# A change to a kernel

A Trainium2 kernel in Tile for eight cores. Each change is traced through the code before it is run; then its result is given, and at the end why.

## The inputs

From the reference program:

~~~python
D_MODEL = 1024
BATCH = 1
SEQ = 2048
DEPTH = 1
CHUNK = 64
QBLOCK = 128
EPS = 1e-6
NEG_INF = -1e30
DA_HEADS = 4
DA_QK_DIM = 64
DA_V_DIM = 128
DA_WIDTH = DA_HEADS * DA_V_DIM
GDN_HEADS = 4
GDN_K_DIM = 128
GDN_V_DIM = 128
GDN_WIDTH = GDN_HEADS * GDN_V_DIM
CONV_K = 4
GDN_CONV_DIM = 2 * GDN_HEADS * GDN_K_DIM + GDN_HEADS * GDN_V_DIM
N_BRANCH = 2
N_GROUPS = 4
EXPERTS_PER_GROUP = 8
N_EXPERTS = N_GROUPS * EXPERTS_PER_GROUP
TOP_K = 2
D_EXPERT = 512
MOE_BLOCK = 128
IN_SPLITS = [DA_HEADS * 2 * DA_QK_DIM, DA_HEADS * 2 * DA_QK_DIM, DA_HEADS * DA_V_DIM,
             GDN_HEADS * GDN_K_DIM, GDN_HEADS * GDN_K_DIM, GDN_HEADS * GDN_V_DIM, GDN_HEADS * GDN_V_DIM,
             GDN_HEADS, GDN_HEADS, N_BRANCH * D_MODEL]
D_IN = sum(IN_SPLITS)
kernel_name = 'hybrid_diffattn_gdn_hmoe_adaln'
~~~

The reference program's inputs, by name, type and shape, before any split over the cores:

~~~text
x: bfloat16 [1, 2048, 1024]
c: bfloat16 [1, 1024]
w_ada: bfloat16 [1, 1024, 6144]
b_ada: bfloat16 [1, 6144]
norm1_gain: bfloat16 [1, 1024]
w_in: bfloat16 [1, 1024, 5640]
da_q_norm: bfloat16 [1, 64]
da_k_norm: bfloat16 [1, 64]
da_lambda_q1: bfloat16 [1, 64]
da_lambda_k1: bfloat16 [1, 64]
da_lambda_q2: bfloat16 [1, 64]
da_lambda_k2: bfloat16 [1, 64]
da_out_norm: bfloat16 [1, 128]
gdn_conv: bfloat16 [1, 4, 1536]
gdn_a_log: bfloat16 [1, 4]
gdn_dt_bias: bfloat16 [1, 4]
gdn_out_norm: bfloat16 [1, 128]
w_branch_a: bfloat16 [1, 512, 1024]
w_branch_b: bfloat16 [1, 512, 1024]
w_out: bfloat16 [1, 1024, 1024]
norm2_gain: bfloat16 [1, 1024]
w_group: bfloat16 [1, 1024, 4]
b_group: bfloat16 [1, 4]
w_router: bfloat16 [1, 1024, 32]
b_router: bfloat16 [1, 32]
w1: bfloat16 [1, 32, 1024, 512]
w3: bfloat16 [1, 32, 1024, 512]
w2: bfloat16 [1, 32, 512, 1024]
~~~

## The kernel

This version passes the check below. Parts that the changes do not touch are left out, as marked.

~~~python
import math
import numpy as np
import ml_dtypes
import concourse.bass as bass
from concourse import mybir
from concourse.kernels.custom_comms import mesh
F = mybir.dt.float32
H = mybir.dt.float16
FR = mybir.dt.float32r
B = mybir.dt.bfloat16
I32 = mybir.dt.int32
U32 = mybir.dt.uint32
ACT = mybir.ActivationFunctionType
OP = mybir.AluOpType
AX = mybir.AxisListType
G8 = [list(range(8))]
EPS = 1e-6
def input_shard_spec():
    c8 = ("core_a", "core_b", "hbm")
    return {"w_ada": (None, None, c8), "b_ada": (None, c8)}
def _consts():
    i = np.arange(128)
# ... lines 23 to 55 left out
    for r in range(8):
        misc[r, :, 0] = 0.0 if r == 0 else 1.0
        for j in range(4):
            misc[r, :, 1 + j] = r + 8 * j
# ... lines 60 to 63 left out
def kernel(tc, ins, outs):
    nc = tc.nc
    dbg = {o.name: o for o in outs[1:]}
    V, S, T, P = nc.vector, nc.scalar, nc.tensor, nc.gpsimd
# ... lines 68 to 78 left out
    with es:
        pc = es.enter_context(tc.sbuf_pool(name="pc", bufs=1))
        ps = es.enter_context(tc.psum_pool(name="ps", bufs=1))
        def psum(shape, dt=F, tag="mm", name="pst"):
            return ps.tile(shape, dt, tag=tag, bufs={"mm": 3, "tp": 2, "at": 3}[tag], name=name)
        rows = pc.tile([96, 128], B, name="rows")
# ... lines 85 to 90 left out
        csb = pc.tile([128, 1280], B, name="csb")
        nc.sync.dma_start(csb[:, 0:128], d_cb[:, 0:128])
        wada = pm.tile([128, 8, 768], B, name="wada")
# ... lines 94 to 96 left out
        xo = pc.tile([128, 2, 1024], B, name="xo")
        xh = pm.tile([8, 1024], B, name="xh")
# ... lines 99 to 102 left out
        misc = pc.tile([128, 8], F, name="misc")
        nc.sync.dma_start(misc[:], d_misc[bass.ds(pid, 1), :, :].rearrange("o p f -> p (o f)"))
        cst = pc.tile([128, 642], F, name="cst")
# ... lines 106 to 111 left out
        ident_ = pc.tile([128, 128], F, name="ident_")
        V.tensor_copy(ident_[:], csb[:, 0:128])
        ident = ident_[:]
        identb = csb[:, 0:128]
        identr = pc.tile([128, 128], FR, name="identr")
        V.tensor_copy(identr[:], identb)
        identh = pc.tile([128, 128], H, name="identh")
        V.tensor_copy(identh[:], identb)
        ones2r = pc.tile([128, 2], FR, name="ones2r")
        V.memset(ones2r[:].bitcast(F), 1.0)
        half2r = pc.tile([128, 2], FR, name="half2r")
        V.memset(half2r[:].bitcast(F), 0.0)
        V.memset(half2r[0:64, 0:1].bitcast(F), 1.0)
        V.memset(half2r[64:128, 1:2].bitcast(F), 1.0)
        negh = pc.tile([128, 1], F, name="negh")
        V.memset(negh[:], -0.5)
        def rsq(dst, src, eps):
            V.tensor_scalar(dst, src, eps, None, OP.add)
            P.tensor_tensor(dst, dst, negh[0:dst.shape[0], :].to_broadcast(list(dst.shape)), OP.pow)
        cols = pc.tile([128, 96], F, name="cols")
        pcol = psum([128, 96], B, tag="tp")
        T.transpose(pcol[:, 0:22], rows[0:22, :], identb[0:22, 0:22])
        V.tensor_copy(cols[:, 0:22], pcol[:, 0:22])
        pcol = psum([128, 96], B, tag="tp")
        T.transpose(pcol[:], rows[:], identb[0:96, 0:96])
        V.tensor_copy(cols[:, 22:96], pcol[:, 22:96])
        conv_c = lambda t, j: cols[:, 30 + t * 12 + j:31 + t * 12 + j]
        V.tensor_scalar(cols[:, 78:79], cols[:, 78:79], 0.8, None, OP.mult)
        V.tensor_scalar(cols[:, 79:80], cols[:, 79:80], 0.5, None, OP.mult)
        V.tensor_scalar(cols[64:128, 80:81], cols[64:128, 80:81], 8.0, None, OP.mult)
        modc = pc.tile([128, 48], F, name="modc")
        th = pm.tile([128, 8], F, name="th")
        S.activation(th[:], cols[:, 0:8], ACT.Tanh, scale=0.5)
        sc = pm.tile([128, 8], F, name="sc")
        V.scalar_tensor_tensor(sc[:], th[:], 1.0, cols[:, 0:8], OP.add, OP.mult)
        V.tensor_scalar(sc[:], sc[:], 0.5, None, OP.mult)
        s2 = pm.tile([128, 8, 2], B, name="s2")
# ... lines 149 to 154 left out
        m6 = pm.tile([128, 6], F, name="m6")
        m12 = pm.tile([128, 12], F, name="m12")
        V.tensor_copy(m12[:], pmod[:])
        mv = m12[:].rearrange("p (j t) -> p j t", t=2)
        V.tensor_tensor(m6[:], mv[:, :, 0], mv[:, :, 1], OP.add)
        V.tensor_tensor(m6[:], m6[:], cols[:, 8:14], OP.add)
        m8 = pc.tile([128, 8, 6], F, name="m8")
        mesh.tile_mesh_allgather_device(tc, m8[:], m6[:], "R P F -> S P R F", replica_groups=G8)
        V.tensor_copy(modc[:], m8[:].rearrange("p r j -> p (r j)"))
        dta = pc.tile([128, 2], B, name="dta")
        lt = pc.tile([128, 4, 64], B, name="lt")
        A1 = pc.tile([128, 8], F, name="A1")
        V.scalar_tensor_tensor(A1[:], modc[:, 8:16], 1.0, cols[:, 14:22], OP.add, OP.mult)
        V.tensor_scalar(A1[:], A1[:], 32.0, None, OP.mult)
        A2 = pc.tile([128, 8], F, name="A2")
        es_r = ExitStack()
        recv = es_r.enter_context(tc.sbuf_pool(name="recv", bufs=1))
        RA = recv.tile([97, 8, 512], FR, name="RA")
        RV = recv.tile([128, 8, 260], H, name="RV")
        RB = recv.tile([128, 8, 512], H, name="RB")
        RG = recv.tile([128, 8, 4], F, name="RG")
        zt = pc.tile([128, 2, 512], H, name="zt")
        gt = pc.tile([128, 2, 2048], H, name="gt")
        es_w = ExitStack()
        pw = es_w.enter_context(tc.sbuf_pool(name="pw", bufs=1))
        hT = pw.tile([128, 8, 2, 132], H, name="hT")
        def xnorm(dst, src, n):
            junk = pm.tile([128, 1024], F, tag="junk", bufs=1, name="junk")
            ss = pm.tile([128, 1], F, tag="ss", bufs=3, name="ss")
            S.activation(junk[0:n, :], src, ACT.Square, accum_out=ss[0:n, :])
            rsq(ss[0:n, :], ss[0:n, :], 1024 * EPS)
            S.activation(dst, src, ACT.Copy, scale=ss[0:n, 0:1])
        xn = pm.tile([128, 2, 1024], F, name="xn")
        xhn = pm.tile([8, 1024], F, name="xhn")
        for t in range(2):
            xnorm(xn[:, t, :], xo[:, t, :], 128)
        xnorm(xhn[:], xh[:], 8)
        pth = psum([128, 8, 8], tag="at")
        for k in range(8):
            T.transpose(pth[:, k, :], xhn[:, k * 128:(k + 1) * 128], ident[0:8, 0:8])
        for k2 in range(4):
# ... lines 196 to 200 left out
            for dk in range(2):
                k = 2 * k2 + dk
                if dk:
                    V.tensor_scalar(hT[:, k, :, 4:132], pt[:, dk, :, :], A1[:, k:k + 1], modc[:, k:k + 1], OP.mult, OP.add)
                else:
                    S.activation(hT[:, k, :, 4:132], pt[:, dk, :, :], ACT.Identity, scale=A1[:, k:k + 1], bias=modc[:, k:k + 1])
        for k in range(8):
# ... lines 208 to 214 left out
        recvC = pC.tile([128, 8, 384], H, name="recvC")
        wa = pC.tile([128, 4, 1024], B, name="wa")
        wbb = pC.tile([128, 4, 1024], B, name="wbb")
        wo = pC.tile([128, 8, 1024], B, name="wo")
        es_s = ExitStack()
        psnd = es_s.enter_context(tc.sbuf_pool(name="psnd", bufs=1, side="right"))
        def load_cols(c0, n=512, hold=None):
            wf = pw.tile([128, 8, 512], B, tag="wf", bufs=5, name="wf")
            for hh in range(2):
                if hold is not None:
                    V.tensor_copy(wf[0:1, hh * 4, 0:2], hold)
                nc.sync.dma_start(wf[:, hh * 4:hh * 4 + 4, 0:n], w_in[hh * 512:(hh + 1) * 512, c0:c0 + n].rearrange("(k p) f -> p k f", p=128))
            return wf
        def tokmm(wf, n, t):
            pq = psum([128, 512], tag="mm")
            for k in range(8):
                T.matmul(pq[:, 0:n], hT[:, k, t, 4:132], wf[:, k, 0:n], start=(k == 0), stop=(k == 7))
            return pq
        def gates_z(c, wf):
            for t in range(2):
                pq = tokmm(wf, 512, t)
                tt = pw.tile([128, 512], F, tag="tz", bufs=2, name="tz")
                S.activation(tt[:], pq[:], ACT.Tanh, scale=0.5)
                if c == 4:
                    V.scalar_tensor_tensor(zt[:, t, :], tt[:], 1.0, pq[:], OP.add, OP.mult)
                else:
                    V.tensor_scalar(gt[:, t, c * 512:(c + 1) * 512], tt[:], 0.5, 0.5, OP.mult, OP.add)
        gcol = lambda c: 3072 if c == 4 else 3592 + c * 512
        sendB = psnd.tile([128, 8, 512], H, tag="send", name="sendB")
        sendG = psnd.tile([128, 8, 4], F, name="sendG")
        gv = sendG[:].rearrange("p (h t) e -> p t h e", t=2)
        for sec in range(3):
            wf = load_cols(1536 + sec * 512, hold=m8[0:1, 7, 0:2] if sec else None)
            if sec == 0:
                V.tensor_copy(cst[0:1, 0:2], m8[0:1, 7, 0:2])
                V.tensor_copy(csb[0:1, 128:130], m8[0:1, 7, 0:2])
            wg = load_cols(gcol((4, 0, 1)[sec]), hold=m8[0:1, 7, 0:2] if sec == 0 else None)
            if sec == 0:
                nc.sync.dma_start(cst[:], d_cf[:, :])
                nc.sync.dma_start(csb[:, 128:1280], d_cb[:, 128:1280])
            if sec < 2:
                psc = psum([128, 4, 2, 2], tag="tp")
            for hd in range(4):
                j = sec * 4 + hd
                pq = psum([128, 2, 132], tag="mm")
                for k in range(8):
                    T.matmul(pq[:], wf[:, k, hd * 128:(hd + 1) * 128], hT[:, k, :, :], start=(k == 0), stop=(k == 7))
                y = pw.tile([128, 2, 128], F, tag="y", bufs=3, name="y")
# ... lines 263 to 265 left out
                tt = pw.tile([128, 2, 128], F, tag="tt", bufs=3, name="tt")
                S.activation(tt[:], y[:], ACT.Tanh, scale=0.5)
                if sec < 2:
                    dst = sendB[:, 2 * hd:2 * hd + 2, sec * 128:sec * 128 + 128]
                    V.scalar_tensor_tensor(dst, tt[:], 1.0, y[:], OP.add, OP.mult)
                    sq = pw.tile([128, 2, 128], FR, tag="sq", bufs=2, name="sq")
                    P.tensor_tensor(sq[:], dst, dst, OP.mult)
                    for t in range(2):
                        T.matmul(psc[:, hd, t, :], sq[:, t, :], ones2r[:], start=True, stop=True)
                    src, c0 = [sendB[:, 2 * hd + t, 128:256] for t in range(2)], 256
                else:
                    sv = pw.tile([128, 2, 128], H, tag="sv", bufs=2, name="sv")
                    V.scalar_tensor_tensor(sv[:], tt[:], 1.0, y[:], OP.add, OP.mult)
                    src, c0 = [sv[:, t, :] for t in range(2)], 384
                if sec:
                    pt = psum([128, 2, 128], H, tag="at")
                    for t in range(2):
                        T.transpose(pt[:, t, :], src[t], identh[:])
                    S.mul(sendB[:, 2 * hd:2 * hd + 2, c0:c0 + 128], pt[:], 1.0 if sec == 1 else 0.5)
                if hd == 1:
                    gates_z((4, 0, 1)[sec], wg)
            if sec < 2:
                for t in range(2):
                    V.tensor_copy(gv[:, t, :, 2 + sec], psc[:, :, t, 0])
        wf = load_cols(3584, 8)
        for t in range(2):
            pq = tokmm(wf, 8, t)
            V.tensor_copy(gv[:, t, :, 0:2], pq[:, 0:8].rearrange("p (e h) -> p h e", e=2))
        mesh.tile_mesh_alltoall_device(tc, RG[:], sendG[:], replica_groups=G8)
        mesh.tile_mesh_alltoall_device(tc, RB[:], sendB[:], replica_groups=G8)
        sendV = psnd.tile([128, 8, 260], H, name="sendV")
        sv4 = sendV[:].rearrange("p s (t d) -> p s t d", d=130)
        V.memset(sv4[:, :, :, 128:129], 1.0)
        V.memset(sv4[:, :, :, 129:130], 0.0)
        wf = load_cols(1024)
        for t in range(2):
            pq = tokmm(wf, 512, t)
            src = pq[:].rearrange("p (h d) -> p h d", d=128)
            dst = sv4[:, :, t, 0:128].rearrange("p (h m) d -> p h m d", m=2)
            V.tensor_copy(dst[:, :, 0, :], src)
            S.copy(dst[:, :, 1, :], src)
        mesh.tile_mesh_alltoall_device(tc, RV[:], sendV[:], replica_groups=G8)
        sendQ = psnd.tile([64, 8, 512], FR, tag="send", name="sendQ")
        wqk = [load_cols(0), load_cols(512)]
        wfs = pw.tile([128, 8, 8, 2, 64], B, name="wfs")
        for qk in range(2):
            for hh in range(2):
                src_ = wqk[qk][:, hh * 4:hh * 4 + 4, :].rearrange("p k (s d) -> p k s d", d=64)
                V.tensor_copy(wfs[:, hh * 4:hh * 4 + 4, :, qk, :], src_) if qk == 0 else S.copy(wfs[:, hh * 4:hh * 4 + 4, :, qk, :], src_)
        for g in range(2):
            raw4 = pw.tile([128, 4, 256], F, tag="si4", bufs=2, name="raw4")
            psc = psum([128, 4, 2, 2], tag="tp")
            for s in range(4):
                pq = psum([128, 2, 128], tag="mm")
                for k in range(8):
                    T.matmul(pq[:], wfs[:, k, g * 4 + s, :, :].rearrange("p e d -> p (e d)"), hT[:, k, :, 4:132], start=(k == 0), stop=(k == 7))
                pqf = pq[:].rearrange("p t f -> p (t f)")
                V.tensor_copy(raw4[:, s, :], pqf)
                sq = pw.tile([128, 256], FR, tag="sq", bufs=2, name="sq")
                S.activation(sq[:], pqf, ACT.Square)
                for t in range(2):
                    T.matmul(psc[:, s, t, :], sq[:, t * 128:(t + 1) * 128], half2r[:], start=True, stop=True)
            rq = pw.tile([128, 16], F, tag="rq", bufs=2, name="rq")
            rsq(rq[:], psc[:].rearrange("p s t e -> p (s t e)"), 64 * EPS)
            rqr = pw.tile([128, 16, 64], FR, tag="rqr2", bufs=1, name="rqr2")
            P.tensor_copy(rqr[:], rq[:].unsqueeze(2).to_broadcast([128, 16, 64]))
            for s in range(4):
                pr_ = psum([128, 2, 128], tag="at")
                for t in range(2):
                    T.matmul(pr_[:, t, :], rqr[:, (s * 2 + t) * 2:(s * 2 + t) * 2 + 2, :].rearrange("p e d -> p (e d)"), identr[:], start=True, stop=True)
                prf = pr_[:].rearrange("p t f -> p (t f)")
                V.scalar_tensor_tensor(sendQ[:, g * 4 + s, 0:256], raw4[0:64, s, :], cols[0:64, 80:81], prf[0:64, :], OP.mult, OP.mult)
                V.scalar_tensor_tensor(sendQ[:, g * 4 + s, 256:512], raw4[64:128, s, :], cols[64:128, 80:81], prf[64:128, :], OP.mult, OP.mult)
        mesh.tile_mesh_alltoall_device(tc, RA[0:64, :, :], sendQ[:], replica_groups=G8)
        V.memset(RA[64:96, :, :].bitcast(F), 0.0)
        V.memset(RA[96:97, :, 256:512].bitcast(F), 1.0)
        nc.sync.dma_start(dta[:, 0:1], ins["gdn_dt_bias"][0, bass.ds(pid // 2, 1)].partition_broadcast(128))
        nc.sync.dma_start(dta[:, 1:2], ins["gdn_a_log"][0, bass.ds(pid // 2, 1)].partition_broadcast(128))
        for n, nm in enumerate(("da_lambda_q1", "da_lambda_k1", "da_lambda_q2", "da_lambda_k2")):
            nc.sync.dma_start(lt[:, n, :], ins[nm][0, :].partition_broadcast(128))
        am = recv.tile([128, 256], B, name="am")
        nc.sync.dma_start(am[:], d_cm[bass.ds(pid, 1), :, :].rearrange("o p f -> p (o f)"))
        nc.sync.dma_start(RA[64:65, :, :].rearrange("p r f -> p (r f)").bitcast(F), d_sl[bass.ds(pid, 1), :, :].rearrange("o p f -> p (o f)"))
# ... lines 349 to 352 left out
        for wt_, nm_, kk in ((wa, "w_branch_a", 4), (wbb, "w_branch_b", 4), (wo, "w_out", 8)):
            S.copy(wt_[0:1, 0, 0:2], hold)
            nc.sync.dma_start(wt_[:], ins[nm_][0].rearrange("(k p) f -> p k f", p=128))
        d_y = [nc.dram_tensor("d_y%d" % c, [2048, 512], B) for c in range(2)]
        d_yr = [nc.dram_tensor("d_yr%d" % c, [2048, 512], B) for c in range(2)]
        zr = pc.tile([128, 512], B, name="zr")
        V.memset(zr[:], 0.0)
        S.mul(zr[0:1, 0:2], hold, 0.0)
        for c in range(2):
            for hh in range(2):
                nc.sync.dma_start(d_y[c][hh * 1024:(hh + 1) * 1024, :].rearrange("(c p) f -> p c f", p=128), zr[:].unsqueeze(1).to_broadcast([128, 8, 512]))
        nlam = pc.tile([128, 1], F, name="nlam")
        with tc.sbuf_pool(name="plam", bufs=1) as pl:
            pr = pl.tile([128, 2, 64], F, name="pr")
            V.tensor_tensor(pr[:], lt[:, 0::2, :], lt[:, 1::2, :], OP.mult)
            sm = pl.tile([128, 2], F, name="sm")
            V.tensor_reduce(sm[:], pr[:], AX.X, OP.add)
            ex = pl.tile([128, 2], F, name="ex")
# ... lines 371 to 373 left out
        if "d_RA" in dbg:
            nc.sync.dma_start(dbg["d_RA"][:, :, :], RA[0:64].bitcast(F))
            nc.sync.dma_start(dbg["d_RV"][:, :, :], RV[:])
            nc.sync.dma_start(dbg["d_RB"][:, :, :], RB[:])
            nc.sync.dma_start(dbg["d_RG"][:, :, :], RG[:])
            nc.sync.dma_start(dbg["d_z"][:, :, :], zt[:])
        if "stop1" in dbg:
            return
        g2b = pc.tile([128, 1024], F, name="g2b")
        g1b = pC.tile([128, 1024], F, name="g1b")
        wr = pC.tile([128, 8, 36], B, name="wr")
        S.copy(wr[0:1, 0, 0:2], hold)
        S.copy(wr[0:1, 0, 32:34], hold)
        nc.sync.dma_start(wr[:, :, 0:32], ins["w_router"][0].rearrange("(k p) f -> p k f", p=128))
        nc.sync.dma_start(wr[:, :, 32:36], ins["w_group"][0].rearrange("(k p) f -> p k f", p=128))
        rb = pC.tile([128, 36], B, name="rb")
        nc.sync.dma_start(rb[:, 0:32], ins["b_router"][0, :].partition_broadcast(128))
        nc.sync.dma_start(rb[:, 32:36], ins["b_group"][0, :].partition_broadcast(128))
        wrf = pC.tile([128, 8, 36], F, name="wrf")
        rbf = pC.tile([128, 36], F, name="rbf")
        def prepare():
            for dst, c0 in ((g1b, 16), (g2b, 40)):
                for hh in range(2):
                    pb = psum([128, 512], tag="tp")
                    for k in range(4):
                        T.matmul(pb[:, k * 128:(k + 1) * 128], modc[:, c0 + hh * 4 + k:c0 + hh * 4 + k + 1].to_broadcast([128, 128]), ident, start=True, stop=True)
                    S.copy(dst[:, hh * 512:(hh + 1) * 512], pb[:])
            P.tensor_copy(wrf[:], wr[:])
            pb = psum([128, 36], tag="tp")
            for k in range(8):
                T.matmul(pb[:], modc[:, 24 + k:25 + k].to_broadcast([128, 128]), wrf[:, k, :], start=(k == 0), stop=(k == 7))
            V.tensor_tensor(rbf[:], pb[:], rb[:], OP.add)
            for k in range(8):
                P.tensor_scalar(wrf[:, k, :], wrf[:, k, :], A2[:, k:k + 1], None, OP.mult)
        sendC = psnd.tile([128, 8, 384], H, tag="send", name="sendC")
# ... lines 409 to 412 left out
        onesf = pg.tile([128, 128], F, name="onesf")
        V.memset(onesf[:], 1.0)
        onesh = pg.tile([128, 128], H, name="onesh")
        V.memset(onesh[:], 1.0)
        dtf = pg.tile([128, 2], F, name="dtf")
# ... lines 418 to 420 left out
        zb = pg.tile([128, 2, 8], F, name="zb")
        V.tensor_scalar(zb[:, 0, :], RG[:, :, 1], dtf[:, 0:1], None, OP.add)
        V.tensor_scalar(zb[:, 1, :], RG[:, :, 0], -1.0, None, OP.mult)
        ab = pg.tile([128, 2, 8], F, name="ab")
        S.activation(ab[:], zb[:], ACT.Abs)
        ln4 = pg.tile([128, 4, 8], F, name="ln4")
        S.activation(ln4[:, 0:2, :], ab[:], ACT.Exp, scale=-1.0)
        V.tensor_scalar(ln4[:, 0:2, :], ln4[:, 0:2, :], 1.0, None, OP.add)
        V.tensor_scalar(ln4[:, 2:4, :], RG[:, :, 2:4].rearrange("p t e -> p e t"), 4 * EPS, None, OP.add)
        S.activation(ln4[:], ln4[:], ACT.Ln)
        sp = pg.tile([128, 2, 8], F, name="sp")
        V.scalar_tensor_tensor(sp[:], zb[:], 0.0, ln4[:, 0:2, :], OP.max, OP.add)
        ggc = pg.tile([128, 8], F, name="ggc")
        V.tensor_scalar(ggc[:], sp[:, 0, :], dtf[:, 1:2], None, OP.mult)
        lnq = pg.tile([128, 8], F, name="lnq")
        V.tensor_scalar(lnq[:], ln4[:, 2, :], -0.5, -0.5 * math.log(128.0), OP.mult, OP.add)
        lnk = pg.tile([128, 8], F, name="lnk")
        V.tensor_scalar(lnk[:], ln4[:, 3, :], -0.5, None, OP.mult)
        gh = pg.tile([128, 2, 8], F, name="gh")
# ... lines 440 to 445 left out
        gcl = pg.tile([128, 16], F, name="gcl")
        gc, gl = gcl[:, 0:8], gcl[:, 8:16]
        egl = pg.tile([128, 2, 8], F, name="egl")
        V.tensor_copy(gcl[:], p1[:, 0:16])
        S.activation(egl[:].rearrange("p a t -> p (a t)"), p1[:, 16:32], ACT.Exp)
        row2 = pg.tile([128, 2, 8], F, name="row2")
        V.tensor_tensor(row2[:, 0, :], gc, lnq[:], OP.add)
        gk = pg.tile([128, 8], F, name="gk")
        V.tensor_tensor(gk[:], lnk[:], sp[:, 1, :], OP.subtract)
        V.tensor_tensor(row2[:, 1, :], gc, gk[:], OP.add)
        hl = pg.tile([128, 2, 2, 8], H, name="hl")
        V.tensor_copy(hl[:, :, 0, :], row2[:])
        V.tensor_tensor(hl[:, :, 1, :], row2[:], hl[:, :, 0, :], OP.subtract)
        nbc = pg.tile([128, 8], F, name="nbc")
        V.tensor_tensor(nbc[:], lnk[:], gc, OP.subtract)
        ex3 = pg.tile([128, 3, 8], F, name="ex3")
# ... lines 462 to 465 left out
        QD = pg.tile([128, 8, 128], FR, name="QD")
        KV = pg.tile([128, 8, 256], H, name="KV")
        QK = pg.tile([128, 8, 128], H, name="QK")
        kd = pg.tile([128, 8, 128], H, name="kd")
        TT = pg.tile([128, 8, 128], H, name="TT")
        es_g2 = ExitStack()
        pg2 = es_g2.enter_context(tc.sbuf_pool(name="pg2", bufs=1, side="right"))
        DG = pg2.tile([128, 4, 8, 128], H, name="DG")
        for n in range(4):
            (V, P)[n % 2].tensor_tensor(DG[:, n, :, :], identh[:].unsqueeze(1).to_broadcast([128, 8, 128]), hl[:, n // 2, n % 2, :].unsqueeze(2).to_broadcast([128, 8, 128]), OP.mult)
        LT = pg2.tile([128, 8, 128], H, name="LT")
        Tm = pg2.tile([128, 8, 128], H, name="Tm")
        P.tensor_copy(Tm[:], ident.unsqueeze(1).to_broadcast([128, 8, 128]))
        P.tensor_copy(TT[:], ident.unsqueeze(1).to_broadcast([128, 8, 128]))
        for q4 in range(2):
            sl4 = slice(q4 * 4, q4 * 4 + 4)
            dg = lambda n: DG[:, n, sl4, :]
            msk = csb[:, 128:256].unsqueeze(1).to_broadcast([128, 4, 128])
            dts = []
            for n in range(2):
# ... lines 486 to 489 left out
                DT = pg2.tile([128, 4, 128], F, tag="DT%d" % n, bufs=2, name="DT")
# ... lines 491 to 496 left out
            er = pg2.tile([128, 4, 128], F, tag="er", bufs=2, name="er")
# ... lines 498 to 500 left out
            for t in range(4):
                T.matmul(pk[:, t, :], RB[:, q4 * 4 + t, 128:256], RB[:, q4 * 4 + t, 128:256], start=True, stop=True)
            for t in range(4):
                T.matmul(pq[:, t, :], RB[:, q4 * 4 + t, 128:256], RB[:, q4 * 4 + t, 0:128], start=True, stop=True)
            V.tensor_tensor(LT[:, sl4, :], pk[:], dts[1][:], OP.mult)
            V.tensor_tensor(QK[:, sl4, :], pq[:], dts[0][:], OP.mult)
            P.tensor_tensor(QD[:, sl4, :], RB[:, sl4, 0:128], er[:], OP.mult)
        for n, (dst, c0) in enumerate(((kd[:], 256), (KV[:, :, 0:128], 256), (KV[:, :, 128:256], 384))):
            for q4 in range(2):
                sl4 = slice(q4 * 4, q4 * 4 + 4)
                P.tensor_tensor(dst[:, sl4, :], RB[:, sl4, c0:c0 + 128], ex3[:, n, sl4].unsqueeze(2).to_broadcast([128, 4, 128]), OP.mult)
        for n in range(6):
            for q4 in range(2):
                sl4 = slice(q4 * 4, q4 * 4 + 4)
                LM = pg2.tile([128, 4, 128], H, tag="LM", bufs=3, name="LM")
                V.tensor_tensor(LM[:], LT[:, sl4, :], csb[:, 256 + n * 128:384 + n * 128].unsqueeze(1).to_broadcast([128, 4, 128]), OP.mult)
                px_ = psum([128, 4, 128], tag="mm")
                for a in range(4):
                    T.matmul(px_[:, a, :], LM[:, a, :], Tm[:, q4 * 4 + a, :], start=True, stop=True)
                X = pg2.tile([128, 4, 128], H, tag="X", bufs=2, name="X")
                S.copy(X[:], px_[:])
                py = psum([128, 4, 128], tag="mm")
                for a in range(4):
# ... lines 524 to 532 left out
        uu = pg3.tile([128, 8, 128], H, name="uu")
        AT = pg3.tile([128, 16, 128], FR, name="AT")
        G = pg3.tile([128, 8, 128], FR, name="G")
        St = pg3.tile([128, 17, 256], FR, name="St")
        for t in range(8):
            pu = psum([128, 256], tag="mm")
            T.matmul(pu[:], TT[:, t, :], KV[:, t, :], start=True, stop=True)
            wf_ = pg3.tile([128, 128], H, tag="wf_", bufs=2, name="wf_")
            S.copy(wf_[:], pu[:, 0:128])
            S.copy(uu[:, t, :], pu[:, 128:256])
            pA = psum([128, 3, 128], tag="mm")
            T.matmul(pA[:, 0, :], wf_[0:64, :], kd[0:64, t, :], start=True, stop=True)
# ... lines 545 to 547 left out
            for a in range(2):
                V.scalar_tensor_tensor(AT[:, 2 * t + a, :], ident, egl[:, a, t:t + 1], (pA1[:] if a else pA[:, 0, :]), OP.mult, OP.subtract)
            V.tensor_tensor(QD[:, t, :], QD[:, t, :].bitcast(F), pA[:, 2, :], OP.subtract)
        V.memset(St[:, 0, 0:128].bitcast(F), 0.0)
# ... lines 552 to 557 left out
        SE = pg3.tile([128, 8, 128], F, name="SE")
        mesh.tile_mesh_allgather_device(tc, SE[:], St[:, 16, 0:128].bitcast(F), "R P F -> S P R F", replica_groups=G8)
        for t in range(8):
            pG = psum([128, 128], tag="mm")
            for a in range(2):
                T.matmul(pG[:, a * 64:a * 64 + 64], St[:, 2 * t + a, 128:256], QD[:, t, a * 64:a * 64 + 64], start=True, stop=True)
            S.copy(G[:, t, :], pG[:])
            po = psum([128, 2, 128], tag="mm")
            T.matmul(po[:], QK[:, t, :], uu[:, t, :].unsqueeze(1).to_broadcast([128, 2, 128]), start=True, stop=False)
            T.matmul(po[:], QD[:, t, :], St[:, 2 * t:2 * t + 2, 0:128], start=False, stop=True)
            S.copy(sendC[0:64, t, 256:384], po[0:64, 0, :])
            S.copy(sendC[64:128, t, 256:384], po[64:128, 1, :])
        Sin = pg3.tile([128, 128], FR, name="Sin")
        V.tensor_scalar(Sin[:], SE[:, bass.ds((pid // 2) * 2, 1), :].rearrange("p o f -> p (o f)"), misc[:, 5:6], None, OP.mult)
# ... lines 572 to 578 left out
        with tc.sbuf_pool(name="pat", bufs=1) as pt_:
            mx = pt_.tile([128, 16, 4], F, name="mx")
            nm = pt_.tile([128, 16], F, name="nm")
            V.memset(mx[:], -3e38)
            def grp(n, off, c, m):
                t, r0 = c // 2, (c % 2) * 4
                return RA[0:n, r0:r0 + m, off + t * 128:off + t * 128 + 128]
            def scores_max(g):
                for i in range(4 * g, 4 * g + 4):
                    for c in range(g + 1):
                        m = 4 if c < g else i - 4 * g + 1
                        n = m * 128
                        pq = psum([128, 512], tag="at")
# ... lines 592 to 599 left out
                nr = pt_.tile([4, 128], FR, tag="nr", bufs=2, name="nr")
# ... lines 601 to 603 left out
            def attend(g):
                PT = []
                for kt in range(4 * g + 4):
# ... lines 607 to 612 left out
                    e = pt_.tile([128, 512], H, tag="PT%d" % (npt[0] % 24), bufs=1, name="PT")
# ... lines 614 to 616 left out
                for rr_ in range(4):
# ... lines 618 to 621 left out
                    il = pt_.tile([128, 1], F, tag="il", bufs=3, name="il")
# ... lines 623 to 630 left out
        es_g.close()
        mesh.tile_mesh_alltoall_device(tc, recvC[:], sendC[:], replica_groups=G8)
        es_s.close()
        es_r.close()
# ... lines 635 to 638 left out
        rall = pc.tile([128, 8, 8], F, name="rall")
        gidx = pc.tile([128, 4], U32, name="gidx")
        px1 = es.enter_context(tc.sbuf_pool(name="px1", bufs=1))
        x1 = px1.tile([128, 2, 1024], F, name="x1")
        d_hall = nc.dram_tensor("d_hall", [2048, 1024], B)
        es_1 = ExitStack()
        pwm = es_1.enter_context(tc.sbuf_pool(name="pwm", bufs=1))
        w1 = pwm.tile([128, 32, 512], B, name="w1")
        w3 = pwm.tile([128, 32, 512], B, name="w3")
        for j in range(4):
            S.copy(w1[0:1, j * 8, 0:2], recvC[0:1, 7, 382:384])
            S.copy(w3[0:1, j * 8, 0:2], recvC[0:1, 7, 382:384])
            nc.sync.dma_start(w1[:, j * 8:(j + 1) * 8, :], ins["w1"][0, bass.ds(pid + 8 * j, 1), :, :].rearrange("o (k p) f -> p (o k) f", p=128))
            nc.sync.dma_start(w3[:, j * 8:(j + 1) * 8, :], ins["w3"][0, bass.ds(pid + 8 * j, 1), :, :].rearrange("o (k p) f -> p (o k) f", p=128))
        with tc.sbuf_pool(name="po", bufs=1, side="right") as po_:
            oaT = po_.tile([128, 4, 256], H, name="oaT")
            obT = po_.tile([128, 4, 256], H, name="obT")
            rv = recvC[:].rearrange("p (h m) f -> p h m f", m=2)
            for t in range(2):
                oa = po_.tile([128, 4, 128], F, tag="oa", bufs=2, name="oa")
                V.scalar_tensor_tensor(oa[:], rv[:, :, 1, t * 128:t * 128 + 128], nlam[:, 0:1], rv[:, :, 0, t * 128:t * 128 + 128], OP.mult, OP.add)
                ob = rv[:, :, t, 256:384]
                ss = po_.tile([128, 8], F, tag="ss8", bufs=2, name="ss8")
                sq = po_.tile([128, 4, 128], F, tag="sq8", bufs=2, name="sq8")
                jk = po_.tile([128, 128], F, tag="jk", bufs=2, name="jk")
# ... lines 664 to 668 left out
                fin = po_.tile([128, 8], F, tag="fin", bufs=2, name="fin")
                V.tensor_scalar(fin[:], ss[:], 2.645e36, None, OP.is_lt)
                rsq(ss[:], ss[:], EPS)
                V.tensor_tensor(ss[:], ss[:], fin[:], OP.mult)
                oah = po_.tile([128, 4, 128], H, tag="oah", bufs=2, name="oah")
                obh = po_.tile([128, 4, 128], H, tag="obh", bufs=2, name="obh")
                zv = zt[:, t, :].rearrange("p (h d) -> p h d", d=128)
                for h in range(4):
                    V.scalar_tensor_tensor(obh[:, h, :], ob[:, h, :], ss[:, 4 + h:5 + h], zv[:, h, :], OP.mult, OP.mult)
                    V.tensor_scalar(oah[:, h, :], oa[:, h, :], ss[:, h:h + 1], None, OP.mult)
                for src, dst, gcol in ((oah, oaT, 78), (obh, obT, 79)):
                    pt = psum([128, 4, 128], H, tag="tp")
                    for h in range(4):
                        T.transpose(pt[:, h, :], src[:, h, :], identh[:])
                    S.activation(dst[:, :, t * 128:(t + 1) * 128], pt[:], ACT.Copy, scale=cols[:, gcol:gcol + 1])
            mT = po_.tile([128, 8, 256], H, name="mT")
            x1r = po_.tile([128, 2, 8, 128], F, name="x1r")
            xb = po_.tile([128, 2, 1024], B, name="xb")
            pay = po_.tile([128, 2, 4], F, name="pay")
            gxf = po_.tile([128, 4], F, name="gxf")
            def send_rows(t):
                mesh.tile_mesh_allgather_device(tc, d_hall[t * 1024:(t + 1) * 1024, :].rearrange("(r p) f -> p r f", p=128), xb[:, t, :], "R P F -> S P R F", replica_groups=G8)
            for t in range(2):
                ma = po_.tile([128, 2, 1024], H, tag="ma", bufs=2, name="ma")
# ... lines 693 to 702 left out
                for hh in range(2):
                    pt = psum([128, 4, 128], tag="tp")
                    for k in range(4):
                        ks_ = slice((hh * 4 + k) * 128, (hh * 4 + k + 1) * 128)
                        for n in range(2):
                            T.matmul(pt[:, k, :], ma[:, n, ks_], identh[:], start=(n == 0), stop=(n == 1))
                    S.copy(mT[:, hh * 4:hh * 4 + 4, t * 128:(t + 1) * 128], pt[:])
                for c in range(2):
                    cs = slice(c * 512, (c + 1) * 512)
# ... lines 712 to 714 left out
                    tg = po_.tile([128, 512], F, tag="tg", bufs=2, name="tg")
                    V.tensor_tensor(tg[:], pm_[:], g1b[:, cs], OP.mult)
                    P.tensor_tensor(x1[:, t, cs], tg[:], xo[:, t, cs], OP.add)
                junk = po_.tile([128, 1024], B, tag="junk2", bufs=2, name="junk2")
                ssx = po_.tile([128, 1], F, tag="ssx", bufs=2, name="ssx")
                S.activation(junk[:], x1[:, t, :], ACT.Square, accum_out=ssx[:])
                rsq(ssx[:], ssx[:], 1024 * EPS)
                S.activation(xb[:, t, :], x1[:, t, :], ACT.Copy, scale=ssx[:, 0:1])
                if t == 0:
# ... lines 724 to 732 left out
                lg = po_.tile([128, 36], F, tag="lg", bufs=2, name="lg")
                V.scalar_tensor_tensor(lg[:], pl_[:], ssx[:, 0:1], rbf[:], OP.mult, OP.add)
                sm = po_.tile([128, 12], F, tag="rsm", bufs=2, name="rsm")
# ... lines 736 to 740 left out
                V.tensor_scalar(sm[:, 8:12], sm[:, 8:12], 1e30, -1e30, OP.mult, OP.add)
                V.tensor_tensor(lg[:, 0:32].rearrange("p (g e) -> p g e", e=8), lg[:, 0:32].rearrange("p (g e) -> p g e", e=8), sm[:, 8:12].unsqueeze(2).to_broadcast([128, 4, 8]), OP.add)
                v8 = po_.tile([128, 8], F, tag="v8", bufs=2, name="v8")
                i8 = po_.tile([128, 8], U32, tag="i8", bufs=2, name="i8")
# ... lines 745 to 753 left out
                e7 = po_.tile([128, 2], U32, tag="e7", bufs=2, name="e7")
# ... lines 755 to 757 left out
            pidx = po_.tile([128, 1], F, name="pidx")
            V.tensor_copy(pidx[:], csb[:, 1168:1169])
            V.tensor_scalar(gxf[:], gxf[:], pidx[:, 0:1], None, OP.add)
            V.tensor_copy(gidx[:], gxf[:])
            mesh.tile_mesh_allgather_device(tc, rall[:], pay[:].rearrange("p t f -> p (t f)"), "R P F -> S P R F", replica_groups=G8)
            send_rows(1)
        es_o.close()
# ... lines 765 to 769 left out
        NB = 7
        with tc.sbuf_pool(name="pe", bufs=1, side="right") as pe:
            w2 = pe.tile([128, 16, 1024], B, name="w2")
            rl = rall[:].rearrange("p r (t f) -> p (r t) f", f=4)
            M4 = pe.tile([128, 4, 16], F, name="M4")
            Mb = pe.tile([128, 2, 4, 16], F, name="Mb")
            evb = misc[:, 1:5].unsqueeze(2).to_broadcast([128, 4, 16])
            for n in range(2):
                V.tensor_tensor(Mb[:, n, :, :], rl[:, :, n].unsqueeze(1).to_broadcast([128, 4, 16]), evb, OP.is_equal)
            V.tensor_tensor(M4[:], Mb[:, 0, :, :], Mb[:, 1, :, :], OP.add)
            onesf = pe.tile([128, 128], F, name="onesf2")
# ... lines 781 to 785 left out
            tot = pe.tile([128, 64], F, name="tot")
            V.tensor_copy(tot[:], pp[:, 64:128])
            d0 = pe.tile([128, 4, 16], F, name="d0")
            V.memset(d0[:], 1.0)
            V.memset(d0[:, :, 0:1], 0.0)
            inc = pe.tile([128, 4, 16], F, name="inc")
            V.tensor_tensor_scan(inc[:].rearrange("p j t -> p (j t)"), d0[:].rearrange("p j t -> p (j t)"), tot[:], 0.0, OP.mult, OP.add)
            nblk = pe.tile([128, 4], F, name="nblk")
            cmpt = pe.tile([128, 4, 16], F, name="cmpt")
            thr = pe.tile([128, 16], F, name="thr")
            V.tensor_scalar(thr[:], cst[:, 512:528], 128.0, None, OP.mult)
            V.tensor_tensor(cmpt[:], inc[:, :, 15:16].to_broadcast([128, 4, 16]), thr[:].unsqueeze(1).to_broadcast([128, 4, 16]), OP.is_gt)
            V.tensor_reduce(nblk[:], cmpt[:], AX.X, OP.add)
            bend = pe.tile([128, 4], F, name="bend")
            one4 = pe.tile([128, 4], F, name="one4")
            V.memset(one4[:], 1.0)
            V.tensor_tensor_scan(bend[:], one4[:], nblk[:], 0.0, OP.mult, OP.add)
            bst = pe.tile([128, 4], F, name="bst")
            V.tensor_tensor(bst[:], bend[:], nblk[:], OP.subtract)
            V.tensor_scalar(bst[:], bst[:], 128.0, None, OP.mult)
            pos = pe.tile([128, 4, 16], F, name="pos")
            V.tensor_tensor(pos[:], inc[:], tot[:].rearrange("p (j t) -> p j t", t=16), OP.subtract)
            V.tensor_tensor(pos[:], pos[:], pp[:, 0:64].rearrange("p (j t) -> p j t", t=16), OP.add)
            V.tensor_tensor(pos[:], pos[:], bst[:].unsqueeze(2).to_broadcast([128, 4, 16]), OP.add)
            V.tensor_scalar(pos[:], pos[:], 1.0, None, OP.add)
            V.tensor_tensor(pos[:], pos[:], M4[:], OP.mult)
            ms = pe.tile([128, 2, 16], F, name="ms")
            wt = pe.tile([128, 2, 16], F, name="wt")
# ... lines 814 to 816 left out
            gs = pe.tile([128, 16], F, name="gs")
            V.tensor_reduce(gs[:], pos[:].rearrange("p j t -> p t j"), AX.X, OP.add)
            V.tensor_scalar(gs[:], gs[:], -1.0, None, OP.add)
            bex_ = pe.tile([128, 20, 4], F, name="bex_")
            V.tensor_tensor(bex_[:], cst[:, 512:532].unsqueeze(2).to_broadcast([128, 20, 4]), bend[:].unsqueeze(1).to_broadcast([128, 20, 4]), OP.is_ge)
            be_ = pe.tile([128, 24], F, name="be_")
            V.tensor_reduce(be_[:, 0:20], bex_[:], AX.X, OP.add)
            V.tensor_scalar(be_[:, 0:20], be_[:, 0:20], 3.0, None, OP.min)
            V.tensor_scalar(be_[:, 20:21], bend[:, 3:4], float(-NB), 0.0, OP.add, OP.max)
            bei = pe.tile([128, 24], I32, name="bei")
            V.tensor_copy(bei[:, 0:21], be_[:, 0:21])
            vals = pe.tile([128, 16, 6], B, name="vals")
            V.tensor_copy(vals[:, :, 0], csb[:, 1152:1168])
            V.tensor_copy(vals[:, :, 1], csb[:, 1169:1185])
            V.tensor_copy(vals[:, :, 2], csb[:, 1168:1169].to_broadcast([128, 16]))
            V.tensor_copy(vals[:, :, 3], wt[:, 0, :])
            V.tensor_tensor(vals[:, :, 4], wt[:, 0, :], vals[:, :, 3], OP.subtract)
            V.memset(vals[:, :, 5], 1.0)
            gi_ = pe.tile([128, 3, 16], I32, name="gi_")
# ... lines 836 to 838 left out
            sb_ = pe.tile([128, 2, 16], F, name="sb_")
            V.tensor_copy(sb_[:], gi_[:, 1:3, :])
            OH = pe.tile([128, 16, 128], B, name="OH")
            ohs = lambda e, r: e.tensor_tensor(OH[:, r, :], cst[:, 512:640].unsqueeze(1).to_broadcast([128, r.stop - r.start, 128]), sb_[:, 0, r].unsqueeze(2).to_broadcast([128, r.stop - r.start, 128]), OP.is_equal)
            def table(nb, bsrc, tag):
                bq = pe.tile([128, 16, nb], B, name="bq" + tag)
                V.tensor_tensor(bq[:], bsrc.unsqueeze(1).to_broadcast([128, 16, nb]), sb_[:, 1, :].unsqueeze(2).to_broadcast([128, 16, nb]), OP.is_equal)
                vb = pe.tile([128, 16, nb, 6], B, name="vb" + tag)
                P.tensor_tensor(vb[:], bq[:].unsqueeze(3).to_broadcast([128, 16, nb, 6]), vals[:].unsqueeze(2).to_broadcast([128, 16, nb, 6]), OP.mult)
                if not tag:
                    ohs(V, slice(0, 16))
# ... lines 850 to 852 left out
                sl = pe.tile([128, nb, 6], F, name="sl" + tag)
                V.tensor_copy(sl[:], pv[:].rearrange("p (b v) -> p b v", v=6))
                fx = pe.tile([128, 4, nb], F, name="fx" + tag)
                V.scalar_tensor_tensor(fx[:, 0, :], sl[:, :, 1], 128.0, sl[:, :, 2], OP.mult, OP.add)
                ix = pe.tile([128, 2, nb], U32, name="ix" + tag)
# ... lines 858 to 865 left out
            def gather(gcol, tag="xg", bufs=NB):
                xg = pe.tile([128, 1024], B, tag=tag, bufs=bufs, name="xg")
                P.indirect_dma_start(out=xg[:], out_offset=None, in_=d_hall[:, :], in_offset=bass.IndirectOffsetOnAxis(ap=gcol, axis=0))
                return xg
            def up(xg, ev):
                xT = pe.tile([128, 8, 128], B, tag="xT", bufs=2, name="xT")
# ... lines 872 to 874 left out
                for k in range(8):
                    if k % 2:
                        V.tensor_scalar(xT[:, k, :], pt[:, k, :], A2[:, k:k + 1], modc[:, 24 + k:25 + k], OP.mult, OP.add)
                    else:
                        S.activation(xT[:, k, :], pt[:, k, :], ACT.Identity, scale=A2[:, k:k + 1], bias=modc[:, 24 + k:25 + k])
                p1 = psum([128, 512], tag="mm")
# ... lines 881 to 885 left out
                th = pe.tile([128, 512], F, tag="th", bufs=2, name="th")
                S.activation(th[:], p1[:], ACT.Silu)
                hid = pe.tile([128, 512], B, tag="hid", bufs=2, name="hid")
                V.tensor_tensor(hid[:], th[:], p3[:], OP.mult)
                return hid
            def turn(hid, tag="hT2", bufs=NB):
                pt2 = psum([128, 4, 128], B, tag="tp")
                for k in range(4):
                    T.transpose(pt2[:, k, :], hid[:, k * 128:(k + 1) * 128], identb)
                hT2 = pe.tile([128, 4, 128], B, tag=tag, bufs=bufs, name="hT2")
                V.tensor_copy(hT2[:], pt2[:])
                return hT2
            def down(hT2, wts, ev, c, wcol, scol):
                py = psum([128, 512], tag="at")
                for k in range(4):
                    T.matmul(py[:], hT2[:, k, :], (wts[:, k, c * 512:(c + 1) * 512] if isinstance(ev, int) else wts[:, bass.ds(ev * 4 + k, 1), c * 512:(c + 1) * 512].rearrange("p o f -> p (o f)")), start=(k == 0), stop=(k == 3))
                yo = pe.tile([128, 512], B, tag="yo", bufs=6, name="yo")
                V.scalar_tensor_tensor(yo[:], py[:], wcol, g2b[:, c * 512:(c + 1) * 512], OP.mult, OP.mult)
                ii = P.indirect_dma_start(out=d_y[c][:, :], out_offset=bass.IndirectOffsetOnAxis(ap=scol, axis=0), in_=yo[:], in_offset=None, bounds_check=2047, oob_is_err=False)
                ii = ii.ins
                if not isinstance(ev, int):
                    tc.declare_no_dep(ii, group="sc%d" % c, reason="distinct rows") if scs[c] else None
                    tc.add_to_no_dep_group("sc%d" % c, ii)
                    scs[c] = True
# ... lines 910 to 912 left out
            bnum = pe.tile([128, 1], F, name="bnum")
            V.memset(bnum[:], float(NB))
            with tc.For_i(0, nx, 1) as iv:
# ... lines 916 to 918 left out
                w2d = pe.tile([128, 4, 1024], B, tag="w2d", bufs=1, name="w2d")
# ... lines 920 to 936 left out
            for c in range(2):
                for b in range(NB):
                    down(hTs[b], w2, evs[b], c, fx[:, 2, b:b + 1], ix[:, 1, b:b + 1])
                mesh.tile_mesh_alltoall_device(tc, d_yr[c][:, :].rearrange("(s p j) f -> p s (j f)", s=8, p=128), d_y[c][:, :].rearrange("(s p j) f -> p s (j f)", s=8, p=128), "R P S F -> S P R F", replica_groups=G8)
            es_1.close()
            pev = es.enter_context(tc.sbuf_pool(name="pev", bufs=1))
            for c in range(2):
                cs = slice(c * 512, (c + 1) * 512)
                ob_ = pe.tile([128, 2, 512], B, tag="ob_", bufs=2, name="ob_")
                every = pev.tile([128, 8, 1024], B, tag="every", bufs=2, name="every")
                for t in range(2):
                    ya = pe.tile([128, 512], B, tag="ya", bufs=2, name="ya")
                    yb = pe.tile([128, 512], B, tag="yb", bufs=2, name="yb")
                    for n, yy in ((0, ya), (1, yb)):
                        P.indirect_dma_start(out=yy[:], out_offset=None, in_=d_yr[c][:, :], in_offset=bass.IndirectOffsetOnAxis(ap=gidx[:, 2 * t + n:2 * t + n + 1], axis=0))
                    ys = pe.tile([128, 512], F, tag="ys", bufs=2, name="ys")
                    V.tensor_tensor(ys[:], ya[:], x1[:, t, cs], OP.add)
                    V.tensor_tensor(ob_[:, t, :], ys[:], yb[:], OP.add)
                mesh.tile_mesh_allgather_device(tc, every[:], ob_[:].rearrange("p t f -> p (t f)"), "R P F -> S P R F", replica_groups=G8)
                for t in range(2):
                    nc.sync.dma_start(outs[0][0][t * 1024:(t + 1) * 1024, cs].rearrange("(r p) f -> p r f", r=8), every[:, :, t * 512:(t + 1) * 512])
~~~

## The check

Each version is built for the chip and then run in the instruction-level simulator with its race detector on. The run must end, and the outputs must be finite and agree with the reference within bounds. A version can fail by a data race, a semaphore race, a deadlock, NaN or inf, wrong values, a read of memory that it has not written, or a refusal by the build. The simulator fills memory that was never written with NaN and refuses most reads of bytes that still belong to an earlier tile. Tile gives a tile its slot at its first write; tiles of one tag take their slots in the order in which the code first writes them, while other ready work may be reordered; a deadlock over slots is found when the kernel is built. The race detector takes semaphore waits and drains, with what follows from them, as order. Queue order serves between TensorE's matmuls and transposes, except in the row-tile case below; on another engine it does not order a compute instruction's write after an earlier compute instruction's read, whatever the distance. It also counts as data races, when nothing orders them, two engines on one PSUM bank and 32-partition quadrant, reads included; two matmuls from different row tiles of one tiling mode into one bank and quadrant; and two Pool instructions in which different Q7 cores both read or both write the same 16 partitions, the cores being counted from each operand's start partition. A wait on an engine's compute instruction covers its earlier compute instructions. Most reads of SBUF or PSUM bytes last written under another tensor's name are refused, padding included.

## Change 1, to the kernel above

~~~diff
--- before.py
+++ after.py
@@ -128,6 +128,19 @@
         def rsq(dst, src, eps):
             V.tensor_scalar(dst, src, eps, None, OP.add)
             P.tensor_tensor(dst, dst, negh[0:dst.shape[0], :].to_broadcast(list(dst.shape)), OP.pow)
+        def rsq_v(pool, dst, src, eps, tag):
+            shp = list(dst.shape)
+            xx, tf, ti = (pool.tile(shp, d, tag=tag + n, bufs=2, name=tag + n) for d, n in ((F, "x"), (F, "f"), (I32, "i")))
+            V.tensor_scalar(xx[:], src, eps, None, OP.add)
+            V.tensor_single_scalar(ti[:], xx[:].bitcast(I32), 1, OP.arith_shift_right)
+            V.tensor_copy(tf[:], ti[:])
+            V.tensor_scalar(tf[:], tf[:], -1.0, 1597463007.0, OP.mult, OP.add)
+            V.tensor_copy(ti[:], tf[:])
+            y = ti[:].bitcast(F)
+            for n in range(3):
+                V.scalar_tensor_tensor(tf[:], y, -0.5, y, OP.mult, OP.mult)
+                V.tensor_tensor(tf[:], tf[:], xx[:], OP.mult)
+                V.scalar_tensor_tensor(dst if n == 2 else y, tf[:], 1.5, y, OP.add, OP.mult)
         cols = pc.tile([128, 96], F, name="cols")
         pcol = psum([128, 96], B, tag="tp")
         T.transpose(pcol[:, 0:22], rows[0:22, :], identb[0:22, 0:22])
@@ -171,8 +184,8 @@
         recv = es_r.enter_context(tc.sbuf_pool(name="recv", bufs=1))
         RA = recv.tile([97, 8, 512], FR, name="RA")
         RV = recv.tile([128, 8, 260], H, name="RV")
-        RB = recv.tile([128, 8, 512], H, name="RB")
-        RG = recv.tile([128, 8, 4], F, name="RG")
+        RB = recv.tile([128, 8, 520], H, name="RB")
+        RG = RB[:, :, 512:520].bitcast(F)
         zt = pc.tile([128, 2, 512], H, name="zt")
         gt = pc.tile([128, 2, 2048], H, name="gt")
         es_w = ExitStack()
@@ -240,9 +253,9 @@
                 else:
                     V.tensor_scalar(gt[:, t, c * 512:(c + 1) * 512], tt[:], 0.5, 0.5, OP.mult, OP.add)
         gcol = lambda c: 3072 if c == 4 else 3592 + c * 512
-        sendB = psnd.tile([128, 8, 512], H, tag="send", name="sendB")
-        sendG = psnd.tile([128, 8, 4], F, name="sendG")
-        gv = sendG[:].rearrange("p (h t) e -> p t h e", t=2)
+        sendB = psnd.tile([128, 8, 520], H, tag="send", name="sendB")
+        sendG = sendB[:, :, 512:520].bitcast(F)
+        gv = sendG.rearrange("p (h t) e -> p t h e", t=2)
         for sec in range(3):
             wf = load_cols(1536 + sec * 512, hold=m8[0:1, 7, 0:2] if sec else None)
             if sec == 0:
@@ -291,7 +304,6 @@
         for t in range(2):
             pq = tokmm(wf, 8, t)
             V.tensor_copy(gv[:, t, :, 0:2], pq[:, 0:8].rearrange("p (e h) -> p h e", e=2))
-        mesh.tile_mesh_alltoall_device(tc, RG[:], sendG[:], replica_groups=G8)
         mesh.tile_mesh_alltoall_device(tc, RB[:], sendB[:], replica_groups=G8)
         sendV = psnd.tile([128, 8, 260], H, name="sendV")
         sv4 = sendV[:].rearrange("p s (t d) -> p s t d", d=130)
@@ -326,9 +338,9 @@
                 for t in range(2):
                     T.matmul(psc[:, s, t, :], sq[:, t * 128:(t + 1) * 128], half2r[:], start=True, stop=True)
             rq = pw.tile([128, 16], F, tag="rq", bufs=2, name="rq")
-            rsq(rq[:], psc[:].rearrange("p s t e -> p (s t e)"), 64 * EPS)
+            rsq_v(pw, rq[:], psc[:].rearrange("p s t e -> p (s t e)"), 64 * EPS, "rn")
             rqr = pw.tile([128, 16, 64], FR, tag="rqr2", bufs=1, name="rqr2")
-            P.tensor_copy(rqr[:], rq[:].unsqueeze(2).to_broadcast([128, 16, 64]))
+            S.copy(rqr[:], rq[:].unsqueeze(2).to_broadcast([128, 16, 64]))
             for s in range(4):
                 pr_ = psum([128, 2, 128], tag="at")
                 for t in range(2):
~~~

### Trace

1. The hunks in order.
 - Hunk 1 adds `rsq_v(pool, dst, src, eps, tag)`: three tiles (`xx` F, `tf` F, `ti` I32), tags `tag+"x"`, `tag+"f"`, `tag+"i"`, bufs=2, VectorE only.
 - Hunk 2 widens `RB` to [128, 8, 520] H. `RG` becomes `RB[:, :, 512:520].bitcast(F)` instead of a tile.
 - Hunk 3 does the same with `sendB`/`sendG`; `gv` is built from the view.
 - Hunk 4 drops the all-to-all of `sendG` into `RG`.
 - Hunk 5 replaces `rsq` with `rsq_v(pw, rq[:], ..., "rn")`, and the `P.tensor_copy` into `rqr` with `S.copy`.

2. Hunk 1, tiles and names. The generator `(pool.tile(shp, d, tag=tag + n, bufs=2, name=tag + n) for d, n in (...))` yields three tiles in order, unpacked into `xx, tf, ti`. Its `n` is local, so `for n in range(3)` does not clash. With `tag="rn"` the tags are "rnx", "rnf", "rni", none used elsewhere in the printed `pw` calls. `dst` is `rq[:]`, so `shp=[128,16]`, 64 bytes per partition each. Two calls (g = 0, 1) use two slots per tag, so neither call waits for a slot.

3. First writes. `V.tensor_scalar(xx[:], src, eps, ...)` writes all of `xx`; the shift writes all of `ti`; `V.tensor_copy(tf[:], ti[:])` writes all of `tf`. Each precedes its first read. `src` is `psc` as [128,16] in PSUM: s = 0..3 and t = 0..1 each run a matmul into `psc[:, s, t, :]`, two columns wide, so 4·2·2 = 16 columns are written. It is the only PSUM input of the instruction, and VectorE may read PSUM.

4. Does the integer part keep its meaning on an fp32 engine? `V.tensor_single_scalar(ti[:], xx[:].bitcast(I32), 1, OP.arith_shift_right)` has I32 on both sides. The Trainium skill, on scalar operands and raw-bit mode, says logical shifts are exact on the 32-bit lane and describes the arithmetic right shift as an ALU operation with saturating amounts. For x = 64 the bits are 0x42800000 = 1115684864; shifted, 557842432. The copy to F converts that to a number, rounded to a step of 32 at that size. The next line gives 1597463007 − 557842432 ≈ 1.0396e9, rounded to a step of 64. Converted back to I32 it is near 0x3DF759DF, which as a float is about 0.1208, against 1/8. The rounding costs about 1e-5 relative at most, while the estimate itself is off by up to 3.4%. The precision loss is harmless.

5. Newton by hand for x = 64, y = 0.1208. n = 0: `tf = (y*-0.5)*y` = −0.007296; times 64 is −0.4670; `(tf+1.5)*y` = 1.0330·0.1208 ≈ 0.12479, into `y`, which is `ti` read as F. n = 1: y² = 0.015573, half times 64 is 0.49832, factor 1.00168, giving about 0.1249996. n = 2 writes `dst`, 0.125 to fp32 rounding. The operand order `(in0 op0 scalar) op1 in1` agrees with `V.scalar_tensor_tensor(A1[:], modc[:, 8:16], 1.0, cols[:, 14:22], OP.add, OP.mult)`, which computes (1+scale)·weight. With a sum of zero x is 6.4e-5, and the result is about 125, finite. This equals the former `pow` with −0.5.

6. In-place writes and the VectorE chain. `y` is output and second input of the same instruction at the same addresses, and `tf` likewise in `tensor_tensor`. Input and output patterns coincide exactly, so no element is overwritten before its own read; `scalar_tensor_tensor` over two tensors cannot split one source over two ports. Each line reads what the previous VectorE line wrote. The Trainium skill's VectorE page warns that the DRAIN does not make this safe without a wait; all these accesses are on Tile tiles outside any critical section, and Tile records RAW, WAR and WAW through the tile and emits the waits. `ti` is accessed as I32 and F, but through one tile, so the bytes stay under one name. All inputs start at partition 0, so no quadrant difference arises.

7. Hunk 2, the view. A row of `RB` is 520 halves = 1040 bytes; the view starts at byte 1024 and spans 16 bytes: 4 floats per rank. Steps of 1040 bytes are 260 floats, offset 256 floats, all whole numbers, and the fp32 start is a multiple of 4. `RG[:, :, 1]`, `RG[:, :, 0]` and `RG[:, :, 2:4].rearrange("p t e -> p e t")` see [128, 8, 4], as before. Whether the builder accepts a size-changing `bitcast` on a strided slice is not shown by a printed line; the arithmetic leaves nothing indivisible.

8. Hunk 3, who writes columns 512:520 of `sendB`? `gv` has [128, t=2, h=4, e=4]. For sec 0 and 1, `V.tensor_copy(gv[:, t, :, 2 + sec], psc[:, :, t, 0])` fills e = 2 and 3 for both t. After the loop `gv[:, t, :, 0:2]` gets e = 0 and 1. With s = 2h + t, all 8 destinations and all 16 bytes are written. Columns 0:128 come from sec 0, 128:256 and 256:384 from sec 1, 384:512 from sec 2. Nothing in the 520 columns is unwritten when the exchange reads them.

9. Slot size. `sendB` needs 8·520·2 = 8320 bytes; tag "send" also holds `sendQ` at 8·512·4 = 16384, so the slot keeps its size. `sendG` (128 bytes) leaves `psnd`; `recv` gains 128 with `RB` and loses 128 with `RG`. `pw` grows by 6·64 = 384 bytes before padding. The totals cannot be formed with pools left out, and the growth is small.

10. Hunk 4, the removed exchange. Which waits went with it? Readers of `RG` waited on its receive; they now read `RB` bytes and wait on the receive of `RB`. The remaining call is after the last `gv` write, so `sendB` is complete in program order. It runs on all eight cores alike, so no core expects an exchange that another omits. `sendQ`'s first write still waits for release of `sendB`, hence for its send. A payload of 520 halves is not a round number, yet `sendV` passes with 260.

11. Does the H exchange alter fp32 bits? Both sides are H, so no cast occurs, and a copy DMA moves bytes. A float's low half can look like an fp16 NaN or inf. Would a finiteness check on the way object? Only the fp32 view is read by arithmetic (`zb`, `ln4`); no compute line takes columns 512:520 as fp16. The printed `RB` reads stop at 512 (`c0 + 128` with c0 = 384). A check inside the transfer is not described; this stays a residual doubt.

12. Hunk 5, `S.copy(rqr[:], rq[:].unsqueeze(2).to_broadcast([128, 16, 64]))`. ScalarE may read and write SBUF; the input step of 0 is a plain pattern, and output shape [128, 16, 64] matches. The FR output is rounded by its producer, as with `S.activation(sq[:], pqf, ACT.Square)` into FR. `rqr2` has bufs=1: at g = 1 the copy waits until g = 0's four rounds of matmuls have read `rqr`; those depend on `rqr` of g = 0 and "at" PSUM slots, released by VectorE reads into `sendQ`. No cycle forms.

13. PSUM in hunk 5: `psc` has one VectorE reader, ordered by Tile after the eight matmuls. The removed GpSimd `pow` never touched PSUM.

14. Weighing: the numerics of `rsq_v` reproduce the reciprocal root, and the packed columns are fully written and delivered under `sendB` and `RB`. The riskiest new access is the fp32 view over half-precision storage carried by the H exchange; `V.tensor_copy(gv[:, t, :, 0:2], ...)` before the single all-to-all closes it. What remains is builder treatment of the resizing bitcast and of fp16-NaN bit patterns. The forecast is that the version passes.

Verdict before the run: it passes the check (chance of passing: 81 in 100).

### Result

The version produced NaN or inf.

~~~text
concourse.bass_interp.WorkerFailure: Worker process crashed during simulation: 1 (exit code 1), 5 (exit code 1)
Worker 1 raised bass_rust.NonfiniteError: sendB_328 has 7 nan elements, 0.010516826923076924%
(The other workers' errors are in this exception's `raised`, and on stderr.)
~~~

## Trying a fix

The message names `sendB` with 7 NaN elements at 0.010516827%, so the operand held 66560 elements: 128 partitions times 520 halves, the slice of one destination. Step 11 raised a check on the transfer and left it as a doubt. `gv` writes fp32 gate values and sums into columns 512:520, and the `RB`/`sendB` exchange then reads those bytes as H. A low half with five set exponent bits and a nonzero fraction is an fp16 NaN, though the float is finite. Widening `sendB` and dropping the F exchange of `sendG` set this off. The repair must carry every word in a type in which sound data is finite. An F view does: fp32 NaN or inf needs a high half starting 0x7F8, itself an fp16 NaN, so finite fp16 pairs never form one.

~~~diff
--- before.py
+++ after.py
@@ -305,5 +305,5 @@
             pq = tokmm(wf, 8, t)
             V.tensor_copy(gv[:, t, :, 0:2], pq[:, 0:8].rearrange("p (e h) -> p h e", e=2))
-        mesh.tile_mesh_alltoall_device(tc, RB[:], sendB[:], replica_groups=G8)
+        mesh.tile_mesh_alltoall_device(tc, RB[:].bitcast(F), sendB[:].bitcast(F), replica_groups=G8)
         sendV = psnd.tile([128, 8, 260], H, name="sendV")
         sv4 = sendV[:].rearrange("p s (t d) -> p s t d", d=130)
~~~

Both sides become [128, 8, 260] F over the same 1040-byte rows, so the bytes, the slot and the waits stay. The gate floats are now seen as floats, and pairs of finite halves stay finite. The risk is a received tile addressed through a resizing view, or a check that goes by the tile's own type. Faults in `rsq_v` or `rqr`, possibly not reached by the first run, also remain possible. The likelier outcome is a pass. Chance of passing: 82 in 100.

The patched version passed the check.

The pass confirms that the exchange was judged in the type of its access, and that the resized views reach the peers' tiles. It was not run on a chip. The patch moves the same bytes as before and only quiets the check; it gives up nothing of the change. The try's "a high half starting 0x7F8" is too narrow: 0x7FC0, or 0xFF80 with the sign set, serves too. `rsq_v` was not tested alone.

## Why change 1 failed

The deciding rule, which the failing and the passing run show together, is that the simulator judges values in the dtype of the access, a transfer included, and not by what the bytes mean. Before the change the gate floats had a tile and an exchange of their own in F, and `sendB` held only fp16 values, so each exchange read its data as what it was.

On a chip the exchange would move the same bytes unharmed, and only the checker objects.

The trace in hindsight. Step 11 went wrong. It asked "Would a finiteness check on the way object?" and closed with "A check inside the transfer is not described; this stays a residual doubt". It weighed only the arithmetic reads and left the transfer's own read open, although the stated check says a version fails by "NaN or inf" without limiting that to arithmetic. Counting would have shown the size of the risk: 4 × 128 = 512 floats per destination slice, low halves near uniform where the value is an fp32 sum, about 1 in 32 a NaN or inf pattern in fp16. That gives about 16 expected if the low halves of all four values are near uniform, the same order as the 7 found, so a check of the transfer in fp16 was very likely to object.

Step 11's "The printed `RB` reads stop at 512" is also false: the debug copy `nc.sync.dma_start(dbg["d_RB"][:, :, :], RB[:])` takes all 520 columns as fp16, though only when the debug outputs are asked for. Step 14 then called `gv`'s complete writes the line that closes the risk; those writes are what create the patterns. Step 4's "near 0x3DF759DF" is consistent: 1597463007 − 557842432 = 1039620575. Its "step of 32" is wrong: 557842432 lies between 2^29 and 2^30, where fp32 steps by 64, which does not change the conclusion that the rounding is harmless. The patched version keeps `rsq_v` and the `S.copy`, and its pass bears out the conclusions of steps 3 to 6 and 12 in the simulator.

To carry over. When data of one dtype is packed into a tile of another, as the fp32 gate values are in a half-precision tile here, check in which dtype each later access, a transfer included, reads those bytes: this simulator rejects non-finite patterns even where the bytes are only moved.
